# A change to a kernel

A Trainium2 kernel in Tile. Each change is traced through the code before it is run; then its result is given, and at the end why.

## The inputs

From the reference program:

~~~python
D_MODEL = 1024
BATCH = 1
SEQ = 1024
DEPTH = 2
N_MIXERS = 2
N_S5_LAYERS = (DEPTH + 1) // 2
N_ATTN_LAYERS = DEPTH // 2
N_META = 16
GRID_W = 64
HEAD_DIM = 64
N_Q_HEADS = D_MODEL // HEAD_DIM
N_KV_HEADS = N_Q_HEADS // 4
Q_PER_KV = N_Q_HEADS // N_KV_HEADS
QKV_WIDTH = (N_Q_HEADS + 2 * N_KV_HEADS) * HEAD_DIM
QUERY_BLOCK = 128
ROPE_THETA = 10000.0
ROPE_AXIS_DIM = HEAD_DIM // 2
QK_EPS = 1e-6
S5_GROUP_CH = 16
S5_GROUPS = D_MODEL // S5_GROUP_CH
S5_STATE = 64
S5_DT_MIN = 1e-3
S5_DT_MAX = 1e-1
D_FF = -(-8 * D_MODEL // (3 * 256)) * 256
LN_EPS = 1e-5
DEEPNORM_ALPHA = (2.0 * DEPTH) ** 0.25
DEEPNORM_BETA = (8.0 * DEPTH) ** -0.25
kernel_name = "hybrid_s5_gqa_deepnorm_encoder"
~~~

The reference program's inputs, by name, type and shape:

~~~text
x: float32 [1, 1024, 1024]
meta_tokens: float32 [16, 1024]
s5_lambda_re: float32 [1, 2, 64, 64]
s5_lambda_im: float32 [1, 2, 64, 64]
s5_log_dt: float32 [1, 2, 64]
s5_b_re: float32 [1, 2, 64, 64, 16]
s5_b_im: float32 [1, 2, 64, 64, 16]
s5_c_re: float32 [1, 2, 64, 16, 64]
s5_c_im: float32 [1, 2, 64, 16, 64]
s5_d: float32 [1, 1024]
s5_w_glu: float32 [1, 1024, 1024]
s5_w_out: float32 [1, 1024, 1024]
attn_w_qkv: float32 [1, 1024, 1536]
attn_q_gain: float32 [1, 64]
attn_k_gain: float32 [1, 64]
attn_w_out: float32 [1, 1024, 1024]
ffn_w_gate: float32 [2, 1024, 2816]
ffn_w_up: float32 [2, 1024, 2816]
ffn_w_down: float32 [2, 2816, 1024]
ln_gain: float32 [2, 2, 1024]
ln_bias: float32 [2, 2, 1024]
~~~

## The kernel

This version passes the check below. Parts that the changes do not touch are left out, as marked.

~~~python
import math
from contextlib import ExitStack
import concourse.bass as bass
import concourse.tile as tile
from concourse import mybir
from concourse._compat import with_exitstack
from concourse.masks import make_identity
FP32 = mybir.dt.float32
FP32R = mybir.dt.float32r
INT32 = mybir.dt.int32
ACTF = mybir.ActivationFunctionType
ALU = mybir.AluOpType
PSUM = bass.MemoryType.PSUM
L = 1040
D = 1024
# ... lines 16 to 25 stand in the diff
def bc(ap, dim, n):
    a = ap.unsqueeze(dim)
    shape = list(a.shape)
    shape[dim] = n
    return a.to_broadcast(shape)
class Pools:
    def __init__(self, tc):
        self.tc = tc
        self.open = {}
    def __call__(self, name, bufs=1, **kw):
        cm = self.tc.tile_pool(name=name, bufs=bufs, **kw)
        p = cm.__enter__()
        self.open[name] = cm
        return p
    def close(self, *names):
        for n in names:
            self.open.pop(n).__exit__(None, None, None)
    def close_all(self):
        for n in list(self.open)[::-1]:
            self.close(n)
def exp_parts(nc, pool, x, shape, name):
    V = nc.vector
    magic = 1.5 * 2.0 ** 23
    n = pool.tile(shape, FP32, name=name + "n")
    f = pool.tile(shape, FP32, name=name + "f")
    q = pool.tile(shape, FP32, name=name + "q")
    i2 = pool.tile(shape, INT32, name=name + "i")
    e = pool.tile(shape, FP32, name=name + "e")
    em = pool.tile(shape, FP32, name=name + "m")
    p2 = i2.bitcast(FP32)
    ts, stt = V.tensor_scalar, V.scalar_tensor_tensor
    M, AD, SU = ALU.mult, ALU.add, ALU.subtract
    ops = [
        lambda: ts(out=x, in0=x, scalar1=-87.0, scalar2=88.0, op0=ALU.max, op1=ALU.min),
        lambda: ts(out=n, in0=x, scalar1=1.0 / math.log(2.0), scalar2=magic, op0=M, op1=AD),
        lambda: ts(out=n, in0=n, scalar1=magic, scalar2=None, op0=SU),
        lambda: stt(out=f, in0=n, scalar=-0.693359375, in1=x, op0=M, op1=AD),
        lambda: stt(out=f, in0=n, scalar=2.12194440054690583e-4, in1=f, op0=M, op1=AD),
        lambda: ts(out=i2, in0=n, scalar1=127.0, scalar2=2.0 ** 23, op0=AD, op1=M),
        lambda: ts(out=q, in0=f, scalar1=1.0 / 5040.0, scalar2=None, op0=M),
    ]
    for c in (720.0, 120.0, 24.0, 6.0, 2.0, 1.0):
        ops.append(lambda c=c: stt(out=q, in0=q, scalar=1.0 / c, in1=f, op0=AD, op1=M))
    ops += [
        lambda: stt(out=e, in0=q, scalar=1.0, in1=p2, op0=AD, op1=M),
        lambda: V.tensor_tensor(out=q, in0=q, in1=p2, op=M),
        lambda: stt(out=em, in0=p2, scalar=1.0, in1=q, op0=SU, op1=AD),
    ]
    return (e, em), ops
def split_const(x, bits, n):
    out = []
    for _ in range(n - 1):
        m, e = math.frexp(x)
        c = math.ldexp(math.floor(m * 2 ** bits), e - bits)
        out.append(c)
        x -= c
    out.append(x)
    return out
def cmul(nc, out_r, out_i, ar, ai, br, bi, t1, t2, eng=None):
    V = eng or nc.vector
    V.tensor_tensor(out=t1, in0=ar, in1=br, op=ALU.mult)
    V.tensor_tensor(out=t2, in0=ai, in1=bi, op=ALU.mult)
    V.tensor_tensor(out=out_r, in0=t1, in1=t2, op=ALU.subtract)
    V.tensor_tensor(out=t1, in0=ar, in1=bi, op=ALU.mult)
    V.tensor_tensor(out=t2, in0=ai, in1=br, op=ALU.mult)
# ... lines 91 to 103 stand in the diff
    U = Uv(acc)
    tab = P("s5_tab")
    tab2 = P("s5_tab2")
    gp = P("s5_g", bufs=2)
    pw_p = P("s5_pw")
    xin = P("s5_xin", bufs=2)
    p1 = P("s5_in")
    xg_p = P("s5_xg")
    pc = P("s5_pc")
    ldt = pc.tile([64, 2], FP32, name="ldt")
    lre3 = pc.tile([64, 2, 64], FP32, name="lre")
    lim3 = pc.tile([64, 2, 64], FP32, name="lim")
    nc.sync.dma_start(out=lre3, in_=a["s5_lambda_re"][0].rearrange("d g p -> g d p"))
    nc.sync.dma_start(out=lim3, in_=a["s5_lambda_im"][0].rearrange("d g p -> g d p"))
    with nc.allow_non_contiguous_dma(reason="small"):
        nc.scalar.dma_start(out=ldt, in_=a["s5_log_dt"][0].rearrange("d g -> g d"))
    dsr = p1.tile([64, CH], FP32, name="dsr")
    def load_param(x):
        r = p1.tile([128, 2048], FP32, tag="raw", name="raw_" + x)
        for i, part in enumerate(("re", "im")):
            h, src = r[64 * i:64 * i + 64], a[f"s5_{x}_{part}"][0]
            if x == "b":
                nc.sync.dma_start(out=h.rearrange("g (d x) -> g d x", d=2), in_=src.rearrange("d g p c -> g d (p c)"))
            else:
                for d in range(2):
                    nc.sync.dma_start(out=h.rearrange("g (c d p) -> g c d p", c=CH, d=2)[:, :, d, :], in_=src[d])
        return r
    XK = {}
    def load_x(q):
        XK[q] = xin.tile([128, T, 256], FP32, tag="XK", name="XK")
        cs = slice(256 * q, 256 * q + 256)
        nc.sync.dma_start(out=XK[q][2:], in_=a["x"][0, 0:1008, cs].rearrange("(k t) d -> k t d", t=T))
        nc.sync.dma_start(out=XK[q][0:2], in_=a["meta_tokens"][:, cs].rearrange("(k t) d -> k t d", t=T))
    XT = xg_p.tile([128, T, CH], FP32, name="XT")
    load_x(0)
    raw_b = load_param("b")
    load_x(1)
    for k in range(2):
        nc.sync.dma_start(out=XT[64 * k:64 * k + 64],
                          in_=a["x"][0, 1008 + T * k:1008 + T * k + T, :].rearrange("t (g c) -> g t c", c=CH))
    def xg_copy(p, n):
        XG = xg_p.tile([128, 4 * n, T, CH], FP32, tag=f"XG{n}", name="XG", bufs=1 if n > 1 else 2)
        src = XK[p // 4][:, :, 64 * (p % 4):64 * (p % 4) + 64 * n]
        A.copy(out=XG, in_=src.rearrange("k t (g c) -> k g t c", c=CH))
        return XG
    def x_main(p, XG):
        b = bank()
        for j in range(4):
            transpose(b[:, 128 * j:128 * j + 128], XG[:, j].rearrange("k t c -> k (t c)"))
        A.copy(out=U[:, 4 * p:4 * p + 4, 0:128], in_=b.rearrange("p (g k) -> p g k", g=4))
    def x_tail():
        b = bank()
        transpose(b[:, :128], XT.rearrange("p t c -> p (t c)"))
        A.copy(out=U[:, :, 128:130], in_=b[:, :128].rearrange("p (k g) -> p g k", k=2))
    def param_T(x, raw):
        PT = tab.tile([128, 2, G, CH], FP32, name=x + "T")
        for h in range(4):
            b = bank()
            for c4 in range(4):
                c = 4 * h + c4
                transpose(b[:, c4 * 128:c4 * 128 + 128], raw[:, c::CH] if x == "b" else raw[:, c * 128:c * 128 + 128])
            A.copy(out=PT[:, :, :, 4 * h:4 * h + 4], in_=b.rearrange("p (c i g) -> p i g c", c=4, g=G))
        return PT[:, 0], PT[:, 1]
    load_x(2)
    raw_c = load_param("c")
    nc.sync.dma_start(out=dsr, in_=a["s5_d"][0].rearrange("(g c) -> g c", c=CH))
    load_x(3)
    A.preload_act_table_set("silu_and_others")
    shp = [64, 128]
    magic = 1.5 * 2.0 ** 23
    t = {n: pc.tile(shp, FP32, name=n) for n in
         ("xr", "th", "kk", "sn", "sh", "cm", "nr", "t1", "t2", "rden")}
    lre = lre3.rearrange("g d p -> g (d p)")
    lim = lim3.rearrange("g d p -> g (d p)")
    dt_, ops = exp_parts(nc, pc, ldt, [64, 2], "dt")
    for o in ops:
        o()
    for src, dst in ((lre3, t["xr"]), (lim3, t["th"])):
        V.tensor_tensor(out=dst.rearrange("g (d p) -> g d p", d=2), in0=src, in1=bc(dt_[0], 2, 64), op=ALU.mult)
    (mag, em), ops = exp_parts(nc, pc, t["xr"], shp, "mg")
    th, kk = t["th"], t["kk"]
    red = [
        lambda: V.tensor_scalar(out=kk, in0=th, scalar1=1.0 / (2.0 * math.pi), scalar2=magic, op0=ALU.mult, op1=ALU.add),
        lambda: V.tensor_scalar(out=kk, in0=kk, scalar1=magic, scalar2=None, op0=ALU.subtract),
    ]
    for c in split_const(2.0 * math.pi, 9, 4):
        red.append(lambda c=c: V.scalar_tensor_tensor(out=th, in0=kk, scalar=-c, in1=th, op0=ALU.mult, op1=ALU.add))
    red.append(lambda: V.tensor_scalar(out=th, in0=th, scalar1=-3.1415925, scalar2=3.1415925, op0=ALU.max, op1=ALU.min))
    red.append(lambda: A.activation(out=t["sh"], in_=th, func=ACTF.Sin, scale=0.5))
    red.append(lambda: A.activation(out=t["sn"], in_=th, func=ACTF.Sin))
    red.append(lambda: V.tensor_tensor(out=t["t1"], in0=lre, in1=lre, op=ALU.mult))
    red.append(lambda: V.tensor_tensor(out=t["t2"], in0=lim, in1=lim, op=ALU.mult))
    red.append(lambda: V.tensor_tensor(out=t["t1"], in0=t["t1"], in1=t["t2"], op=ALU.add))
    red.append(lambda: V.reciprocal(out=t["rden"], in_=t["t1"]))
    XG0 = xg_copy(0, 4)
    for i in range(max(len(red), len(ops))):
        for lst in (red, ops):
            if i < len(lst):
                lst[i]()
    for p in range(4):
        x_main(p, XG0[:, 4 * p:4 * p + 4])
    AC = pc.tile([64, 4, 128], FP32, name="AC")
    cm, nr, sh, sn, t1, t2, rden = (t[n] for n in ("cm", "nr", "sh", "sn", "t1", "t2", "rden"))
    V.scalar_tensor_tensor(out=cm, in0=sh, scalar=-2.0, in1=sh, op0=ALU.mult, op1=ALU.mult)
    V.tensor_tensor(out=AC[:, 1], in0=mag, in1=sn, op=ALU.mult)
    V.scalar_tensor_tensor(out=nr, in0=cm, scalar=1.0, in1=em, op0=ALU.add, op1=ALU.mult)
    V.tensor_tensor(out=nr, in0=nr, in1=cm, op=ALU.add)
    V.tensor_scalar(out=AC[:, 0], in0=nr, scalar1=1.0, scalar2=None, op0=ALU.add)
    u1 = pc.tile(shp, FP32, name="u1")
    u2 = pc.tile(shp, FP32, name="u2")
    V.tensor_tensor(out=t1, in0=nr, in1=lre, op=ALU.mult)
    V.tensor_tensor(out=t2, in0=AC[:, 1], in1=lim, op=ALU.mult)
    V.tensor_tensor(out=u1, in0=AC[:, 1], in1=lre, op=ALU.mult)
    V.tensor_tensor(out=u2, in0=nr, in1=lim, op=ALU.mult)
    V.tensor_tensor(out=t1, in0=t1, in1=t2, op=ALU.add)
    V.tensor_tensor(out=u1, in0=u1, in1=u2, op=ALU.subtract)
    V.tensor_tensor(out=AC[:, 2], in0=t1, in1=rden, op=ALU.mult)
    V.tensor_tensor(out=AC[:, 3], in0=u1, in1=rden, op=ALU.mult)
    acT = pw_p.tile([128, 4, G], FP32, name="acT")
# ... lines 223 to 232 stand in the diff
    PO.memset(PW[:, 0, 0], 1.0)
# ... lines 234 to 239 stand in the diff
        x_main(4 + p, XG1[:, 4 * p:4 * p + 4])
    for n in (1, 2, 4):
        s1 = w1[:, :n * G].rearrange("p (n g) -> p n g", g=G)
        s2 = w2[:, :n * G].rearrange("p (n g) -> p n g", g=G)
# ... lines 244 to 250 stand in the diff
        parts = [(rs, src[rs, 0, sl], src[rs, 1, sl]) for rs, sl in ((fw, sf), (bw, sb))]
        for rs, re, im in parts:
            eng.tensor_tensor(out=dst[1][rs], in0=re, in1=im, op=ALU.add)
            eng.tensor_tensor(out=dst[2][rs], in0=im if sign > 0 else re, in1=re if sign > 0 else im, op=ALU.subtract)
        yield
        for rs, re, im in parts:
            A.copy(out=dst[0][rs], in_=re)
    for _ in tables(V, G3, PW, slice(8, 0, -1), slice(1, 9), 1):
        pass
    Cr, Ci = param_T("c", raw_c)
    dsk = tab.tile([CH, G], FP32, name="dsk")
    b = bank()
    transpose(b[:CH, :G], dsr)
    A.copy(out=dsk, in_=b[:CH, :G])
    Cs = tab.tile([128, G, CH], FP32, name="Cs")
    xs_p = P("s5_xs", side="right")
    XS = xs_p.tile([128, NK, 2, G], FP32, name="XS")
    PO.memset(XS[:, 0], 0.0)
    NB = 4
    def g_batch(gb):
        gs = slice(NB * gb, NB * gb + NB)
# ... lines 272 to 279 stand in the diff
        V.tensor_tensor(out=k2, in0=k1, in1=k2, op=ALU.subtract)
        V.tensor_tensor(out=k3, in0=k1, in1=k3, op=ALU.add)
        W = gp.tile([128, NB, 2, 128], FP32, tag="W", name="W")
        for c2, src in enumerate((k2, k3)):
            b = bank()
            for j in range(NB):
                transpose(b[:, j * 128:(j + 1) * 128], src[:, j].rearrange("p s c -> p (s c)"))
            A.copy(out=W[:, :, c2, :], in_=b.rearrange("p (g m) -> p g m", g=NB))
        return W
    def x_batch(gb, W):
        for j0 in range(0, NB, 2):
            b = psx.tile([128, 2, 512], FP32, tag="bx", name="bx")
            g = NB * gb + j0
            for j in range(2):
                for c2 in range(2):
                    PE.matmul(b[0:64, j, c2 * NK:c2 * NK + NK - 1], W[:, j0 + j, c2, 0:64], U[:, g + j, 0:NK - 1],
# ... lines 296 to 311 stand in the diff
    def E(c2, g):
        return Eh[2 * g // G][:, c2, g % (G // 2)]
    def e_batch(gb):
        gs = slice(NB * gb, NB * gb + NB)
        g0 = NB * gb % (G // 2)
        q_r, q_s, q_d = (bc(q[:, :, gs].rearrange("p s g -> p g s"), 3, CH) for q in E3)
        c_r, c_i, c_s = (bc(c[:, gs], 2, T) for c in (Cr, Ci, Cs))
        er, ei = (Eh[2 * gb // NG][:, i, g0:g0 + NB] for i in range(2))
        PO.tensor_tensor(out=ek, in0=c_s, in1=q_r, op=ALU.mult)
        PO.tensor_tensor(out=er, in0=c_i, in1=q_s, op=ALU.mult)
        PO.tensor_tensor(out=er, in0=ek, in1=er, op=ALU.subtract)
# ... lines 323 to 341 stand in the diff
        W = Wn
    for q in range(4):
# ... lines 344 to 353 stand in the diff
    A.mul(SB[:, 1, 1], PW[:, 1, 8], -1.0)
    P.close("s5_pw", "s5_g", "s5_tab2")
    Eh[1] = P("s5_e1", side="right").tile([128, 2, G // 2, T, CH], FP32, name="E1")
    rp = P("s5_r")
    TA = rp.tile([128, 2, G], FP32, name="TA")
    TS = rp.tile([128, 2, G], FP32, name="TS")
    def inside(gb):
        gs = slice(NB * gb, NB * gb + NB)
        dI = rp.tile([CH, NB, CH], FP32, tag="dI", name="dI")
        PO.tensor_tensor(out=dI, in0=bc(ident[:CH, :CH], 1, NB), in1=bc(dsk[:, gs], 2, CH), op=ALU.mult)
        yield 2
        b = bank()
        for j in range(NB):
            g = NB * gb + j
            for c2, src in enumerate((Br, Bi)):
                for d in range(2):
                    r = slice(64 * d, 64 * d + 64)
                    PE.matmul(b[32 * d:32 * d + CH, j * 128:(j + 1) * 128], src[r, g],
                              E(c2, g)[r].rearrange("p s c -> p (s c)"), start=(c2 == 0), stop=(c2 == 1))
        yield 6
        Z = rp.tile([CH, NB, 2 * T - 1, CH], FP32, tag="Z", name="Z", bufs=2)
        bv = b[:64].rearrange("p (g s c) -> p g s c", g=NB, s=T)
        f0 = rp.tile([CH, NB, CH], FP32, tag="f0", name="f0")
        A.copy(out=f0, in_=bv[0:16, :, 0, :])
        A.copy(out=Z[:, :, 0:T, :], in_=bv[32:48])
        A.copy(out=Z[:, :, T:, :], in_=bv[0:16, :, 1:T, :])
        PO.tensor_tensor(out=dI, in0=dI, in1=f0, op=ALU.add)
        PO.tensor_tensor(out=Z[:, :, T - 1, :], in0=Z[:, :, T - 1, :], in1=dI, op=ALU.add)
        yield 8
        M0 = rp.tile([128, NB, 128], FP32, tag="M0", name="M0", bufs=2)
        Zf = Z.rearrange("p g s c -> p g (s c)")
        for t in range(T):
            o = (T - 1 - t) * CH
            nc.sync.dma_start(out=M0[CH * t:CH * t + CH], in_=Zf[:, :, o:o + 128])
        yield Y_AT
        banks = []
        for j0 in range(0, NB, 2):
            b = bank()
            for j in range(2):
                PE.matmul(b[:, j * NK:(j + 1) * NK], M0[:, j0 + j], U[:, NB * gb + j0 + j, :], start=True, stop=True)
            banks.append(b)
        yield Y_AT + 3
        for j0, b in zip(range(0, NB, 2), banks):
            g = NB * gb + j0
            A.copy(out=U[:, g:g + 2, :], in_=b[:, :2 * NK].rearrange("p (g k) -> p g k", g=2))
    def swap(lo, hi):
        n = hi - lo
        t = bank().rearrange("p (k c g) -> p k c g", c=2, g=G)[64:, :n]
        m0, m1 = NK - hi, NK - lo
        A.copy(out=t, in_=XS[64:, lo:hi])
        yield
        for cs, cp in [(slice(0, 2), A.copy)] if lo else [(slice(0, 1), A.copy), (slice(1, 2), V.tensor_copy)]:
            cp(out=XS[64:, lo:hi, cs], in_=XS[64:, m1 - 1:m0 - 1 if m0 else None:-1, cs])
            cp(out=XS[64:, m0:m1, cs], in_=t[:, ::-1, cs])
    work = {}
    cuts = [65, 61, 57, 53, 49, 45, 41, 37, 33, 29, 25, 21, 17, 13, 10, 7, 4, 0]
    sw = [(lo, hi) for hi, lo in zip(cuts, cuts[1:])]
    begun = []
    IN = {}
    def inputs(i):
        n = min(4, NK - i)
        t = psc.tile([128, 4, 2, G], FP32, tag="in", name="IN", bufs=2)
        A.copy(out=t[:, :n], in_=XS[:, i:i + n])
        for k in range(n):
            IN[i + k] = t[:, k]
# ... lines 419 to 427 stand in the diff
            if i >= work[gb][1]:
                at = next(work[gb][0], None)
# ... lines 430 to 436 stand in the diff
        V.tensor_tensor(out=TA, in0=SB[:, 0], in1=st, op=ALU.mult)
        V.tensor_tensor(out=TB, in0=SB[:, 1], in1=st, op=ALU.mult)
        V.tensor_tensor(out=TS, in0=TA, in1=bi, op=ALU.add)
        V.tensor_tensor(out=nx, in0=TS, in1=TB[:, ::-1], op=ALU.add)
        if sw and len(begun) < 2 and i > NK // 2:
            begun.append((sw[0][0], swap(*sw.pop(0))))
            next(begun[-1][1])
        while begun and NK - 1 - begun[0][0] <= i - 1:
            next(begun.pop(0)[1], None)
    for gb in list(work):
        for _ in work.pop(gb)[0]:
            pass
    P.close("s5_r", "s5_tab")
    split = late()
    y_p = P("s5_y", bufs=2)
    assert not sw and len(begun) == 1
    next(begun.pop()[1], None)
    ys = {}
    for ft in range(KT):
        for g0 in range(8 * ft, 8 * ft + 8, 2):
            b = bank()
            for j in range(2):
                g = g0 + j
                for c2 in range(2):
                    PE.matmul(b[:, j * NK:(j + 1) * NK], E(c2, g).rearrange("p s c -> p (s c)"), XS[:, :, c2, g],
                              start=(c2 == 0), stop=(c2 == 1))
            V.tensor_tensor(out=U[:, g0:g0 + 2, :], in0=U[:, g0:g0 + 2, :],
                            in1=b[:, :2 * NK].rearrange("p (g k) -> p g k", g=2), op=ALU.add)
        for _ in range({1: 2, 7: 1}.get(ft, 0)):
            split()
        if ft % 2:
            dst = ydram[(ft - 1) * 128:(ft + 1) * 128].rearrange("(g c) t k -> t c g k", c=CH)
            for t in range(T):
                eng = nc.gpsimd if t % 4 == 3 else nc.sync
                eng.dma_start(out=dst[t], in_=U[16 * t:16 * t + 16, 8 * ft - 8:8 * ft + 8, :])
            if ft < LATE_FT:
                for f in (ft - 1, ft):
# ... lines 474 to 480 stand in the diff
    return y
def gelu(nc, acc, y, ft):
    nc.scalar.activation(out=acc[:, ft, :].rearrange("p (k t) -> p t k", t=T), in_=y, func=ACTF.Gelu)
def Uv(acc):
    return acc.rearrange("p f (g k) -> p (f g) k", k=NK)
class Weights:
    def __init__(self, nc, n_units, n_raw):
        self.nc, self.nu, self.nr = nc, n_units, n_raw
        self.src = []
        self.centre = {}
        self.on_pool = set()
        self.raw = []
        self.unit = []
        self.free = []
        self.base = 0
        self.limit = 10 ** 6
    def add(self, src, shape):
        self.src.append((src, shape))
        self.free.append(False)
        return len(self.src) - 1
    def dma(self):
        while len(self.raw) < min(len(self.src), len(self.unit) + self.nr):
            src, shape = self.src[len(self.raw)]
            r = self.rp.tile([128, 1024], FP32, tag="raw", name="raw")
            if len(shape) == 2:
                r3 = r.rearrange("p (a b) -> p a b", a=shape[0])
                self.nc.sync.dma_start(out=r3, in_=src)
            else:
                self.nc.sync.dma_start(out=r, in_=src)
            self.raw.append(r)
    def split(self):
        n = len(self.unit)
        self.dma()
        r = self.raw[n]
        u = self.up[(n - self.base) % self.nu // (self.nu // 2)].tile([128, 2, 1024], FP32R, tag="unit", name="unit")
        A, V = self.nc.scalar, self.nc.vector
        c = self.centre.get(n, False)
        if c is None:
            m = self.rp.tile([128, 1], FP32, tag="mean", name="mean")
            A.activation(out=u[:, 1], in_=r, func=ACTF.Copy, scale=-1.0 / 1024, accum_out=m)
            c = m
        if c is False:
            A.copy(out=u[:, 0], in_=r)
            E = self.nc.gpsimd if n in self.on_pool else V
            E.tensor_tensor(out=u[:, 1], in0=r, in1=u[:, 0].bitcast(FP32), op=ALU.subtract)
        else:
            w = 1024 // c.shape[1]
            for i in range(c.shape[1]):
                x = slice(w * i, w * i + w)
                A.activation(out=u[:, 0, x], in_=r[:, x], func=ACTF.Identity, bias=c[:, i:i + 1])
                V.scalar_tensor_tensor(out=u[:, 1, x], in0=r[:, x], scalar=c[:, i:i + 1], in1=u[:, 0, x].bitcast(FP32),
                                       op0=ALU.add, op1=ALU.subtract)
        self.unit.append(u)
        self.dma()
    def tick(self):
        n = len(self.unit)
        if n < min(len(self.src), self.limit) and (n < self.nu or self.free[n - self.nu]):
            self.split()
    def get(self, n):
        while len(self.unit) <= n:
            assert len(self.unit) < self.nu or self.free[len(self.unit) - self.nu], (len(self.unit), n)
# ... lines 542 to 557 left out
class Net:
    def __init__(self, nc, tc, P, a):
        self.nc, self.tc, self.P, self.a = nc, tc, P, a
        self.bg = []
        self.ln_s = {}
    def group_done(self, work=HALF, tick=True):
        if tick:
            self.w.tick()
        for it in list(self.bg):
            it[1] -= work
            while it in self.bg and it[1] <= 0:
                self.bg_step(it)
    def bg_step(self, it):
        try:
            it[1] += next(it[0])
        except StopIteration:
            self.bg.remove(it)
    def start(self, gen, key):
        it = [gen, 0, key]
        self.bg.append(it)
        self.bg_step(it)
        return it
    def flush(self, key):
        for it in list(self.bg):
            while it[2] == key and it in self.bg:
                self.bg_step(it)
    def bank(self, name="bk"):
        return self.ps.tile([128, 512], FP32, tag="b", name=name)
# ... lines 586 to 594 left out
    def rstd(self, v, eps, n, pool):
        A, V = self.nc.scalar, self.nc.vector
        y = pool.tile([128, 348], FP32, tag="y", name="rs_y", bufs=2)[:, :n]
        u = pool.tile([128, 348], FP32, tag="u", name="rs_u", bufs=2)[:, :n]
        A.activation(out=y, in_=v, func=ACTF.Ln, bias=eps)
        A.activation(out=y, in_=y, func=ACTF.Exp, scale=-0.5)
        A.activation(out=u, in_=y, func=ACTF.Square)
        V.scalar_tensor_tensor(out=u, in0=v, scalar=eps, in1=u, op0=ALU.add, op1=ALU.mult)
        V.scalar_tensor_tensor(out=u, in0=u, scalar=3.0, in1=y, op0=ALU.subtract, op1=ALU.mult)
        return u
    def ln_square(self, t, o, on_dve=False):
# ... lines 606 to 612 left out
        if o > 1:
            (nc.vector if on_dve else nc.gpsimd).tensor_tensor(out=part, in0=part, in1=sq, op=ALU.add)
    def layer_norm(self, tok, ln, last=False, save=None):
        nc = self.nc
        V, A, PE, PO = nc.vector, nc.scalar, nc.tensor, nc.gpsimd
# ... lines 618 to 622 left out
        yield (3,3,3)[tok] if ln == 1 else 3.0
        v = self.bank()[:, :n]
# ... lines 625 to 630 left out
        def finish(k):
            if not last:
                V.scalar_tensor_tensor(out=self.Hl[:, k, t0:t0 + n], in0=x[k], scalar=bias(k),
                                       in1=self.Hh[:, k, t0:t0 + n].bitcast(FP32), op0=ALU.add, op1=ALU.subtract)
        for k in range(KT):
# ... lines 636 to 640 left out
            if k % 2:
                yield 1.8
        finish(KT - 2)
        finish(KT - 1)
        def residual():
            yield (20.,20.,20.)[tok] if ln == 1 else 28.0
            sz = tp.tile([128, 348], FP32, tag="s", name="lnz", bufs=2)[:, :n]
            for k in range(1, KT):
                PO.tensor_tensor(out=sz, in0=x[0] if k == 1 else sz, in1=x[k], op=ALU.add)
                yield 0.9
            yield 4.0
            mz = self.bank()[:, :n]
            PE.matmul(mz, self.ones, sz, start=True, stop=True)
            for k in range(KT):
                b = self.bias_c[:, 8 * ln + k:8 * ln + k + 1]
                V.scalar_tensor_tensor(out=x[k], in0=x[k], scalar=b, in1=mz, op0=ALU.add, op1=ALU.subtract)
                yield 0.9
# ... lines 658 to 662 left out
    def split(self, k, t0, n):
        x = self.acc[:, k, t0:t0 + n]
        h = self.Hh[:, k, t0:t0 + n]
        self.nc.scalar.copy(out=h, in_=x)
# ... lines 667 to 670 left out
    def terms(self, units, j, tok):
        t0, n = TOK[tok]
        out = []
        for k in range(KT):
            u = self.w.get(units[k // 4])
            c = (k % 4) * 256 + j * 128
            out.append((u[:, 0, c:c + 128], u[:, 1, c:c + 128], self.Hh[:, k, t0:t0 + n], self.Hl[:, k, t0:t0 + n]))
        return out
    def add_square(self, wt, c0):
        v = wt.rearrange("(k p) n -> p k n", p=128)
        return [self.w.add(v[:, 4 * h:4 * h + 4, c0:c0 + 256], (4, 256)) for h in range(2)]
    def linear(self, pairs, evac, after=None, tail=1, phases=None):
        np_ = len(pairs)
        seq = []
        if phases:
            banks = {}
            for n, (prepare, ks) in enumerate(phases):
                prepare(ks)
                for t in range(3):
                    for j in range(2):
                        if n == 0:
                            banks[j, t] = self.bank()[:, :TOK[t][1]]
# ... lines 693 to 704 left out
        for i, j, t, end in seq:
            b = self.bank()[:, :TOK[t][1]]
# ... lines 707 to 713 left out
    def ffn(self, i, units, ln, last=False, save=None):
        nc = self.nc
        V, A = nc.vector, nc.scalar
        n_ch = NF // 2
        def gate_up(c, gt, f, t):
            ug, uu, _ = units[c]
# ... lines 720 to 722 left out
            bg = self.bank()[:, :n]
            self.prod(bg, self.terms(ug, f, t))
            self.group_done()
            bu = self.bank()[:, :n]
# ... lines 727 to 731 left out
            A.copy(out=gh, in_=sg)
            V.tensor_tensor(out=gt[:, 1, f, t0:t0 + n], in0=sg, in1=gh.bitcast(FP32), op=ALU.subtract)
            self.group_done()
        def down(c, gt, t):
# ... lines 736 to 739 left out
            for o in range(KT):
                b = self.bank()[:, :n]
                tm = []
                for f in range(2):
                    u = self.w.get(ud[f])
                    tm.append((u[:, 0, o * 128:(o + 1) * 128], u[:, 1, o * 128:(o + 1) * 128],
# ... lines 746 to 748 left out
                if c == 0:
                    V.scalar_tensor_tensor(out=x, in0=x, scalar=ALPHA, in1=b, op0=ALU.mult, op1=ALU.add)
                else:
                    V.tensor_tensor(out=x, in0=x, in1=b, op=ALU.add)
# ... lines 753 to 772 left out
    def rope(self, b, t, dst, gcol, rmat, wait=3.0):
        nc = self.nc
        V, A, PE = nc.vector, nc.scalar, nc.tensor
# ... lines 776 to 779 left out
        A.copy(out=raw, in_=b)
        A.activation(out=sq, in_=b, func=ACTF.Square)
        yield wait
        ms = self.bank()[:, :n]
        PE.matmul(ms, self.blk, sq, start=True, stop=True)
        ro = self.bank()[:, :n]
        PE.matmul(ro, rmat, raw, start=True, stop=True)
        u = self.rstd(ms, self.eps_qk, n, tp)
        V.scalar_tensor_tensor(out=raw, in0=raw, scalar=gcol, in1=self.cos[:, t0:t0 + n], op0=ALU.mult, op1=ALU.mult)
        V.tensor_tensor(out=sq, in0=self.sin[:, t0:t0 + n], in1=ro, op=ALU.mult)
        V.tensor_tensor(out=raw, in0=raw, in1=sq, op=ALU.add)
        V.scalar_tensor_tensor(out=dst, in0=raw, scalar=-0.5, in1=u, op0=ALU.mult, op1=ALU.mult)
    def attention(self, rest_v, free):
        nc, P = self.nc, self.P
        V, A, PE, PO = nc.vector, nc.scalar, nc.tensor, nc.gpsimd
        acc, lp = self.acc, self.ln_p
        kps = [P("a_k0", side="right")]
        qp = P("a_q", bufs=3, side="right")
# ... lines 798 to 802 left out
        def rows(par):
            return slice(64 * par, 64 * par + 64)
        def mask_rows(KB):
            PO.memset(KB[64:66, :L].bitcast(FP32), 0.0)
            PO.memset(KB[64:66, L:].bitcast(FP32), MASK)
        def k_stack(j):
# ... lines 809 to 813 left out
            for t0, n in TOK:
                ts = slice(t0, t0 + n)
                A.copy(out=KA[rows(par), ts], in_=k[:, ts])
                yield
                V.tensor_tensor(out=KA[rows(1 - par), ts], in0=k[:, ts], in1=KA[rows(par), ts].bitcast(FP32), op=ALU.subtract)
                yield
            A.copy(out=KA[:, L:], in_=KA[:, :TP - L].bitcast(FP32))
            nc.sync.dma_start(out=KB[:64].bitcast(FP32), in_=KA[rows(par)].bitcast(FP32))
            yield
        def v_stack(j):
            v = self.vf[:, :, 64 * j:64 * j + 64]
            VA = VAs[j] = vp.tile([128, KBS, 128], FP32R, tag="VA", name="VA")
            for n, ks in ((KB_N, slice(0, 4)), (KB_N, slice(4, KBS - 1)), (nkey(KBS - 1), slice(KBS - 1, KBS))):
                A.copy(out=VA[:n, ks, :64], in_=v[:n, ks])
                yield
                PO.tensor_tensor(out=VA[:n, ks, 64:], in0=v[:n, ks], in1=VA[:n, ks, :64].bitcast(FP32), op=ALU.subtract)
                yield
        def q_pair(h):
# ... lines 832 to 834 left out
            for t0, n in TOK:
                ts = slice(t0, t0 + n)
                A.copy(out=QH[:, ts], in_=q[:, ts])
                yield
                PO.tensor_tensor(out=QL[:, ts], in0=q[:, ts], in1=QH[:, ts].bitcast(FP32), op=ALU.subtract)
                yield
            pairs[h // 2] = (QH, QL)
        def q_stack(h):
# ... lines 843 to 845 left out
            PO.memset(QB[64:66].bitcast(FP32), 1.0)
# ... lines 847 to 851 left out
        def first():
# ... lines 853 to 858 left out
            PO.memset(QB[64:66].bitcast(FP32), 1.0)
            A.copy(out=KA[rows(0), :L], in_=k)
            V.tensor_copy(out=QA[rows(0)], in_=q)
            V.tensor_copy(out=QA[rows(1)], in_=q)
            A.copy(out=KB[:64, :L], in_=k)
            V.tensor_tensor(out=KA[rows(1), :L], in0=k, in1=KA[rows(0), :L].bitcast(FP32), op=ALU.subtract)
            V.tensor_tensor(out=QB[:64], in0=q, in1=QA[rows(0)].bitcast(FP32), op=ALU.subtract)
            A.copy(out=KA[:, L:], in_=KA[:, :TP - L].bitcast(FP32))
            A.copy(out=KB[:64, L:], in_=KB[:64, :TP - L].bitcast(FP32))
            qs[0] = (QA, QB)
        def rem_stack(j):
            RA = sp.tile([128, 128], FP32R, tag="RA", name="RA", bufs=1)
            RB = sp.tile([66, 128], FP32R, tag="RB", name="RB", bufs=1)
            PO.memset(RA[:, 64:].bitcast(FP32), 0.0)
            PO.memset(RB[:64, 64:].bitcast(FP32), 0.0)
            PO.memset(RB[64:66].bitcast(FP32), 1.0)
            va, vb = (x[:, :64].rearrange("p (a b n) -> p a b n", a=2, b=2) for x in (RA, RB))
            for hp in range(2):
                q = acc[rows(hp), 2 * j:2 * j + 2, 256 * NP:]
                for r in range(2):
                    A.copy(out=va[rows(r), :, hp], in_=q)
# ... lines 880 to 896 left out
        def scores(k):
# ... lines 898 to 900 left out
            for t in range(3):
                ks = slice(348 * t, 348 * t + 348)
# ... lines 903 to 907 left out
            k.P = k.u.P[k.i] = pp.tile([128, TP], FP32, tag="P", name="P", bufs=4)
            A.activation(out=k.P.rearrange("p (t n) -> p t n", t=3), in_=k.S[:, :, :348], func=ACTF.Exp, bias=k.mx, accum_out=k.l)
        def norm(k):
            V.reciprocal(out=k.l, in_=k.l)
            PO.tensor_scalar(out=k.P, in0=k.P, scalar1=k.l, scalar2=1.0, op0=ALU.mult, op1=ALU.mult)
        def kts(s):
            return range(2 * s, min(2 * s + 2, KBS))
        def turn(u, s):
# ... lines 916 to 923 left out
        def high(u, s):
            m, w, n, full = part(u, s)
            u.ph[s] = pp.tile([128, n], FP32R, tag=f"ph{n}", name="ph", bufs=full)
            A.copy(out=u.ph[s][:m, :w], in_=u.t[s][:m, :w])
# ... lines 928 to 940 left out
        def out_lo(u):
            u.tmp = lp.tile([128, 348], FP32, tag="sq", name="tmp", bufs=4)[:64, :u.w]
            A.copy(out=u.tmp, in_=u.o[64:, :u.w])
        def out(u):
            tmp = u.tmp
            if u.p < NP:
                x = acc[rows(u.h % 2), u.h // 2, 256 * u.p:256 * u.p + 256]
                V.tensor_tensor(out=x, in0=u.o[:64, :u.w], in1=tmp, op=ALU.add)
                return
            o, t4 = (x.rearrange("p (a b n) -> p a b n", a=2, b=2) for x in (u.o[:64, :u.w], tmp))
            for hp in range(2):
                x = acc[rows(hp), 2 * u.j:2 * u.j + 2, 256 * NP:]
                V.tensor_tensor(out=x, in0=o[:, :, hp], in1=t4[:, :, hp], op=ALU.add)
        def run(gen):
            for _ in gen:
                pass
# ... lines 957 to 960 left out
        P.close("ps")
        kps.append(P("a_k1"))
# ... lines 963 to 965 left out
        ps_s = P("ps_s", bufs=2, space=PSUM)
        ps_t = P("ps_t", bufs=2, space=PSUM)
# ... lines 968 to 982 left out
        def piece():
            while extra:
                try:
                    next(extra[0])
# ... lines 987 to 990 left out
        for n, u in enumerate(units):
# ... lines 992 to 996 left out
            turn(u, 0)
# ... lines 998 to 1000 left out
            turn(u, 1)
# ... lines 1002 to 1011 left out
            turn(u, 2)
# ... lines 1013 to 1023 left out
            turn(u, 3)
            low(u, 2)
            turn(u, 4)
# ... lines 1027 to 1040 left out
            if p == 1 and h % 4 < 2 and u.j + 1 < 4:
                extra.append((k_stack, v_stack)[h % 4](u.j + 1))
            if p == 2 and h + 2 < NH:
                if h % 2 == 0:
                    while extra and (h + 2) // 2 not in pairs:
# ... lines 1046 to 1052 left out
        P.close("ps_t", "ps_s", "a_p", "a_s", "a_v", "a_k1", "a_q", "a_k0")
        self.ps = P("ps", bufs=8, space=PSUM)
def whole(nc, tc, a, out):
    P = Pools(tc)
    N = Net(nc, tc, P, a)
    V, A, PE, PO = nc.vector, nc.scalar, nc.tensor, nc.gpsimd
    dr = P("dram", space=bass.MemoryType.DRAM)
    xdram = dr.tile([D, T, NK], FP32, name="xdram")
    xres = dr.tile([D, L], FP32, name="xres")
    hres = dr.tile([D, L], FP32, name="hres")
    ydram = dr.tile([D, T, NK], FP32, name="ydram")
# ... lines 1064 to 1068 left out
    PO.memset(N.ones, 1.0 / D)
    N.eps_ln = con.tile([128, 1], FP32, name="eps_ln")
    PO.memset(N.eps_ln, LN_EPS)
    N.eps_qk = con.tile([128, 1], FP32, name="eps_qk")
    PO.memset(N.eps_qk, QK_EPS)
# ... lines 1074 to 1079 left out
    def ffn_units(i):
        r = []
        for c in range(NF // 2):
            ug = N.add_square(a["ffn_w_gate"][i], 256 * c)
            uu = N.add_square(a["ffn_w_up"][i], 256 * c)
            ud = [w.add(a["ffn_w_down"][i][(2 * c + f) * 128:(2 * c + f + 1) * 128, :], (1024,)) for f in range(2)]
            w.centre.update({n: None for n in ud})
            r.append((ug, uu, ud))
# ... lines 1088 to 1106 left out
    PO.memset(N.blk, 0.0)
    for i in range(2):
        PO.memset(N.blk[64 * i:64 * i + 64, 64 * i:64 * i + 64], 1.0 / 64)
    N.ps = P("ps", bufs=8, space=PSUM)
# ... lines 1111 to 1115 left out
    w.up.append(P("w_unit1", bufs=NU // 2))
    N.ln_p = P("ln", bufs=2, side="right")
    def open_small():
        N.tmp = P("tmp", bufs=3, side="right")
    open_small()
    yst = P("yst", bufs=2, side="right")
    rowp = P("rows", bufs=2, side="right")
# ... lines 1123 to 1135 left out
    def small():
        smr = rowp.tile([68, 128], FP32, name="smr", bufs=1)
        rpm = rowp.tile([128, 128], FP32, name="rpm", bufs=1)
        yield 12.0
# ... lines 1140 to 1145 left out
        yield 3.0
        b = N.bank()
        PE.transpose(b[:, :66], smr[:66], ident[:66, :66])
        V.tensor_copy(out=N.small, in_=b[:, :66])
        yield 3.0
        PE.matmul(b[:, 128:160], N.ones, N.small[:, 32:64], start=True, stop=True)
        bm = rowp.tile([128, 4], FP32, name="bm", bufs=1)
        V.tensor_reduce(out=bm, in_=b[:, 128:160].rearrange("p (l k) -> p l k", k=KT), axis=mybir.AxisListType.X, op=ALU.add)
        V.tensor_tensor(out=N.bias_c.rearrange("p (l k) -> p l k", k=KT),
                        in0=N.small[:, 32:64].rearrange("p (l k) -> p l k", k=KT), in1=bc(bm, 2, KT), op=ALU.subtract)
        V.tensor_scalar(out=N.small[:, :32], in0=N.small[:, :32], scalar1=-0.5, scalar2=None, op0=ALU.mult)
        V.tensor_scalar(out=N.small[:, 64:65], in0=N.small[:, 64:65], scalar1=0.125, scalar2=None, op0=ALU.mult)
        V.tensor_scalar(out=rq, in0=rpm, scalar1=N.small[:, 64:65], scalar2=None, op0=ALU.mult)
        V.tensor_scalar(out=rk, in0=rpm, scalar1=N.small[:, 65:66], scalar2=None, op0=ALU.mult)
    def centre_x():
        yield 6.0
        sx = yst.tile([128, T, NK], FP32, tag="sx", name="sx", bufs=1)
        ys = [load_y(nc.sync, yst, xdram, k) for k in range(2)]
        for k in range(KT):
            yield 3.5
            if k:
                PO.tensor_tensor(out=sx, in0=ys[0] if k == 1 else sx, in1=ys[k], op=ALU.add)
                ys.append(load_y(nc.sync, yst, xdram, (k + 1) % KT))
        ys.append(load_y(nc.sync, yst, xdram, 1))
        yield 8.0
        sf = sx.rearrange("p t k -> p (t k)")
        for t0, n in TOK:
            b = N.bank()[:, :n]
            PE.matmul(b, N.ones, sf[:, t0:t0 + n], start=True, stop=True)
            A.copy(out=sf[:, t0:t0 + n], in_=b)
        for k in range(KT):
            yield 2.6
            xn = yst.tile([128, T, NK], FP32, tag="xn", name="xn", bufs=1).rearrange("p t k -> p (t k)")
            PO.tensor_tensor(out=xn.rearrange("p (k t) -> p t k", t=T), in0=ys[KT + k], in1=sx, op=ALU.subtract)
            nc.gpsimd.dma_start(out=xres[128 * k:128 * k + 128], in_=xn)
            if k + 2 < KT:
                ys.append(load_y(nc.sync, yst, xdram, k + 2))
# ... lines 1183 to 1185 left out
        A.activation(out=sg, in_=b, func=ACTF.Sigmoid)
        x = acc[:, o, t0:t0 + n]
        V.tensor_tensor(out=x, in0=x, in1=sg, op=ALU.mult)
# ... lines 1189 to 1196 left out
    def res_evac(o, t, b):
        t0, n = TOK[t]
        x = acc[:, o, t0:t0 + n]
        V.scalar_tensor_tensor(out=x, in0=x, scalar=ALPHA, in1=b, op0=ALU.mult, op1=ALU.add)
# ... lines 1201 to 1205 left out
    def row_means(wt, units, pool, name, wait, pace):
# ... lines 1207 to 1210 left out
        def gen():
            yield wait
            rows = []
            for k in range(KT + 1):
                if k < KT:
                    rows.append(pool.tile([128, 1024], FP32, tag="rows", name="rows"))
# ... lines 1217 to 1220 left out
                yield pace
# ... lines 1222 to 1225 left out
    N.linear(glu, glu_evac, after=resplit(xres), phases=[(glu_phase, (k, k + 1)) for k in range(0, KT, 2)])
    for key in ("small", "centre", "sout"):
        N.flush(key)
    P.close("rows", "yst")
    N.linear(sout, res_evac, after=lambda t: N.start(N.layer_norm(t, 0), ("ln", t)), tail=2)
    N.gt_p = P("gt", side="right")
    rowp = P("rows", bufs=2, side="right")
# ... lines 1233 to 1235 left out
    P.close("rows")
    P.close("gt")
    P.close("tmp")
    kvp = P("kv", side="right")
    kfp = P("kf", side="right")
    N.kf = kfp.tile([128, 2, L], FP32, name="kf")
    N.vf = kvp.tile([128, KBS, 256], FP32, name="vf")
    tabp = P("ropetab", side="right")
# ... lines 1244 to 1257 left out
    def values(kt, us):
        n = KB_N if kt < KBS - 1 else L - KB_N * (KBS - 1)
        b = N.bank()
        tm = []
        ks = slice(KB_N * kt, KB_N * kt + n)
        for k in range(KT):
            u = w.get(us[k // 4])
            c = (k % 4) * 256
            tm.append((N.Hh[:, k, ks], N.Hl[:, k, ks], u[:, 0, c:c + 256], u[:, 1, c:c + 256]))
        N.prod(b[:n, :256], tm)
        A.copy(out=N.vf[:n, kt, :], in_=b[:n, :256])
    A.preload_act_table_set("natural_log_exp_and_others")
    for t in range(3):
        flush_ln(t)
        for j in range(2):
            b = N.bank()[:, :TOK[t][1]]
# ... lines 1274 to 1282 left out
    P.close("w_unit1")
# ... lines 1284 to 1290 left out
    def free():
# ... lines 1292 to 1294 left out
        P.close("H")
    N.attention(rest, free)
    w.limit = len(w.src)
    P.close("ropetab", "kf", "kv")
    w.up.append(P("w_unit1", bufs=NU // 2))
# ... lines 1300 to 1303 left out
    N.linear(aout, res_evac, after=lambda t: N.start(N.layer_norm(t, 2), ("ln", t)), tail=2)
    N.gt_p = P("gt", side="right")
    N.ffn(1, f1, 3, last=True)
    outp = P("outp", bufs=3, side="right")
    for t in range(3):
# ... lines 1309 to 1311 left out
        while c0 < t0 + n:
            m = min(128, t0 + n - c0)
            ot = outp.tile([128, D], FP32, tag="ot", name="ot")
            for h in range(2):
                b = N.bank()
                for f in range(4):
                    PE.transpose(b[:m, f * 128:(f + 1) * 128], acc[:, 4 * h + f, c0:c0 + m], ident)
                if h:
                    A.copy(out=ot[:m, 512:], in_=b[:m])
# ... lines 1321 to 1345 left out
def kernel(**inputs):
    import numpy as _np
    import concourse.bacc as _bacc
    from concourse.bass_utils import run_bass_kernel_spmd as _run
# ... lines 1350 to 1362 left out
~~~

## The check

Each version is built for the chip and then run in the instruction-level simulator with its race detector on. The run must end, and the outputs must be finite and agree with the reference within bounds. A version can fail by a data race, a semaphore race, a deadlock, NaN or inf, wrong values, a read of memory that it has not written, or a refusal by the build. The simulator fills memory that was never written with NaN and refuses most reads of bytes that still belong to an earlier tile. Tile gives a tile its slot at its first write; tiles of one tag take their slots in the order in which the code first writes them, while other ready work may be reordered; a deadlock over slots is found when the kernel is built.

## Change 1, to the kernel above

~~~diff
--- before.py
+++ after.py
@@ -16,10 +16,9 @@
 KT = 8
 G = 64
 LATE_FT = 4
-EARLY = 4
 Y_AT = 18
 X_AT, E_AT = 2, 10
-E_PACE, L_PACE = 7.9, 6.2
+E_PACE, L_PACE, L_AT = 6.0, 6.2, 10
 CH = 16
 T = 8
 NK = L // T
@@ -91,13 +90,10 @@
     V.tensor_tensor(out=out_i, in0=t1, in1=t2, op=ALU.add)
 def s5_phase(nc, tc, P, a, ident, acc, xres, ydram, late):
     V, A, PE, PO = nc.vector, nc.scalar, nc.tensor, nc.gpsimd
-    ps = [P("s5_ps", bufs=3, space=PSUM)]
-    psx = P("s5_psx", space=PSUM)
-    pst = P("s5_pst", space=PSUM)
-    turn = [0]
+    ps = P("s5_ps", bufs=4, space=PSUM)
+    psx = P("s5_psx", bufs=2, space=PSUM)
     def bank(name="b"):
-        turn[0] += 1
-        return ps[turn[0] % 5 // 3 if len(ps) > 1 else 0].tile([128, 512], FP32, tag="b", name=name)
+        return ps.tile([128, 512], FP32, tag="b", name=name)
     def transpose(out, x):
         n = x.shape[0]
         PE.transpose(out, x, ident[:n, :n])
@@ -223,10 +219,6 @@
     b = bank()
     for k in range(4):
         transpose(b[:, k * 64:k * 64 + 64], AC[:, k, :])
-    Br, Bi = param_T("b", raw_b)
-    x_tail()
-    Hs = tab2.tile([128, G, CH], FP32, name="Hs")
-    PO.tensor_tensor(out=Hs, in0=Br, in1=Bi, op=ALU.add)
     w1 = pw_p.tile([128, 512], FP32, name="w1")
     w2 = pw_p.tile([128, 512], FP32, name="w2")
     PW = pw_p.tile([128, 2, 9, G], FP32, name="PW")
@@ -234,6 +226,10 @@
     PO.memset(PW[:, 1, 0], 0.0)
     V.tensor_copy(out=PW[:, :, 1], in_=b[:, :128].rearrange("p (k g) -> p k g", k=2))
     A.copy(out=acT, in_=b[:, :256].rearrange("p (k g) -> p k g", k=4))
+    Br, Bi = param_T("b", raw_b)
+    x_tail()
+    Hs = tab2.tile([128, G, CH], FP32, name="Hs")
+    PO.tensor_tensor(out=Hs, in0=Br, in1=Bi, op=ALU.add)
     P.close("s5_pc")
     XG1 = xg_copy(4, 4)
     for p in range(4):
@@ -244,7 +240,7 @@
         cmul(nc, PW[:, 0, n + 1:2 * n + 1], PW[:, 1, n + 1:2 * n + 1],
              PW[:, 0, 1:n + 1], PW[:, 1, 1:n + 1],
              bc(PW[:, 0, n], 1, n), bc(PW[:, 1, n], 1, n), s1, s2)
-    G3 = [tab2.tile([128, T, G], FP32, name="G0")] + [pst.tile([128, T, G], FP32, name=f"G{i}") for i in (1, 2)]
+    G3 = [tab2.tile([128, T, G], FP32, name=f"G{i}") for i in range(3)]
     E3 = [tab.tile([128, T, G], FP32, name=f"E{i}") for i in range(3)]
     fw, bw = slice(0, 64), slice(64, 128)
     def tables(eng, dst, src, sf, sb, sign):
@@ -272,8 +268,7 @@
         shp = [128, NB, T, CH]
         q_r, q_s, q_d = (bc(q[:, :, gs].rearrange("p s g -> p g s"), 3, CH) for q in G3)
         h_r, h_i, h_s = (bc(h[:, gs], 2, T) for h in (Br, Bi, Hs))
-        k1 = pst.tile(shp, FP32, tag="k1", name="k1")
-        k2, k3 = (gp.tile(shp, FP32, tag=f"k{i}", name=f"k{i}") for i in (2, 3))
+        k1, k2, k3 = (gp.tile(shp, FP32, tag=f"k{i}", name=f"k{i}") for i in range(3))
         V.tensor_tensor(out=k1, in0=h_s, in1=q_r, op=ALU.mult)
         V.tensor_tensor(out=k2, in0=h_i, in1=q_s, op=ALU.mult)
         V.tensor_tensor(out=k3, in0=h_r, in1=q_d, op=ALU.mult)
@@ -296,16 +291,16 @@
                               start=True, stop=True)
                     PE.matmul(b[64:128, j, c2 * NK:c2 * NK + NK - 1], W[:, j0 + j, c2, 64:128], U[:, g + j, NK - 1:0:-1],
                               start=True, stop=True)
-            for c2 in range(2):
-                A.copy(out=XS[:, 1:NK, c2, g:g + 2],
-                       in_=b[:, :, c2 * NK:c2 * NK + NK - 1].rearrange("p g k -> p k g"))
+            A.copy(out=XS[:, 1:NK, :, g:g + 2],
+                   in_=b[:, :, :2 * NK].rearrange("p g (c k) -> p k c g", c=2)[:, :NK - 1])
     PC = pw_p.tile([128, 2, T, G], FP32, name="PC")
     s1 = w1.rearrange("p (n g) -> p n g", g=G)
     s2 = w2.rearrange("p (n g) -> p n g", g=G)
     def out_side():
-        PO.tensor_tensor(out=Cs, in0=Cr, in1=Ci, op=ALU.add)
-        cmul(nc, PC[:, 0], PC[:, 1], PW[:, 0, 0:8], PW[:, 1, 0:8], bc(acT[:, 2], 1, T), bc(acT[:, 3], 1, T), s1, s2, eng=PO)
-        yield from tables(PO, E3, PC, slice(0, 8), slice(7, None, -1), -1)
+        cmul(nc, PC[:, 0], PC[:, 1], PW[:, 0, 0:8], PW[:, 1, 0:8], bc(acT[:, 2], 1, T), bc(acT[:, 3], 1, T), s1, s2)
+        for _ in tables(V, E3, PC, slice(0, 8), slice(7, None, -1), -1):
+            pass
+        V.tensor_tensor(out=Cs, in0=Cr, in1=Ci, op=ALU.add)
     NG = G // NB
     ek = tab.tile([128, NB, T, CH], FP32, name="ek")
     Eh = {}
@@ -323,19 +318,18 @@
         PO.tensor_tensor(out=ei, in0=c_r, in1=q_d, op=ALU.mult)
         PO.tensor_tensor(out=ei, in0=ei, in1=ek, op=ALU.subtract)
     W = g_batch(0)
-    side = out_side()
     for gb in range(NG):
         p = 8 + gb - X_AT
         if 8 <= p < NG:
             x_main(p, nxg)
-        if gb in (1, 6):
-            next(side, None)
         if gb == E_AT:
             P.close("s5_xg", "s5_in", "s5_xin")
             Eh[0] = P("s5_e0", side="right").tile([128, 2, G // 2, T, CH], FP32, name="E0")
-            for b in range(EARLY):
-                e_batch(b)
-        Wn = g_batch(gb + 1) if gb + 1 < NG else None
+        if gb + 1 < NG:
+            Wn = g_batch(gb + 1)
+        else:
+            Wn = None
+            out_side()
         if 7 <= p < NG - 1:
             nxg = xg_copy(p + 1, 1)
         x_batch(gb, W)
@@ -344,10 +338,9 @@
         dst = xres[q * 256:q * 256 + 256].rearrange("(g c) t k -> t c g k", c=CH)
         for t in range(T):
             nc.sync.dma_start(out=dst[t], in_=U[16 * t:16 * t + 16, 16 * q:16 * q + 16, :])
-    P.close("s5_pst", "s5_psx")
-    ps.append(P("s5_ps2", bufs=2, space=PSUM))
+    P.close("s5_psx")
     psc = P("s5_psc", space=PSUM)
-    SBT = psc.tile([128, 3, 2, G], FP32, name="SB")
+    SBT = psc.tile([128, 4, 2, G], FP32, name="SB")
     SB, TB = SBT[:, :2], SBT[:, 2]
     A.copy(out=SB[:, 0], in_=bc(PW[:, 0, 8], 1, 2))
     A.copy(out=SB[:, 1, 0], in_=PW[:, 1, 8])
@@ -419,9 +412,9 @@
     inputs(2)
     for i in range(2, NK):
         for gb in range(NG):
-            if i == 2 + int(E_PACE * (gb - EARLY)):
+            if i == 2 + int(E_PACE * gb):
                 e_batch(gb)
-            l0 = 3 + int(L_PACE * gb)
+            l0 = L_AT + int(L_PACE * gb)
             if i == l0:
                 work[gb] = [inside(gb), l0]
         for gb in list(work):
@@ -430,7 +423,7 @@
                 if at is None:
                     del work[gb]
                 else:
-                    work[gb][1] = 3 + int(L_PACE * gb) + at
+                    work[gb][1] = L_AT + int(L_PACE * gb) + at
         if i % 4 == 2 and i + 4 < NK:
             inputs(i + 4)
         st, nx, bi = XS[:, i - 1], XS[:, i], IN.pop(i)
@@ -474,7 +467,7 @@
                     ys[f] = load_y(nc.scalar, y_p, ydram, f)
                 for f in (ft - 1, ft):
                     gelu(nc, acc, ys[f], f)
-    P.close("s5_e1", "s5_e0", "s5_xs", "s5_psc", "s5_ps2", "s5_ps", "s5_y")
+    P.close("s5_e1", "s5_e0", "s5_xs", "s5_psc", "s5_ps", "s5_y")
 def load_y(eng, pool, src, ft, tag="y"):
     y = pool.tile([128, T, NK], FP32, tag=tag, name="y", bufs=2 if tag == "y" else 1)
     eng.dma_start(out=y, in_=src[ft * 128:(ft + 1) * 128])
~~~

### Trace

1. Hunks in order.
 - Constants: `EARLY` goes, `E_PACE` 7.9 to 6.0, `L_AT = 10` is new.
 - PSUM pools: `s5_ps` 3 to 4 buffers, `s5_psx` 1 to 2, `s5_pst` and `turn` go.
 - `param_T("b")`, `x_tail`, `Hs` move below the copies out of the AC bank.
 - `G1`, `G2` move from PSUM to `tab2`; `k1` moves to `gp`, tags k0 to k2.
 - `x_batch`: two copies into XS become one.
 - `out_side`: vector engine in place of Pool, no longer a generator, called at the last `gb`; early `e_batch` calls go.
 - `s5_ps2` goes; `SBT` has 4 rows instead of 3.
 - The recurrence uses the new paces; the final close loses `s5_ps2`.

2. PSUM banks. A bank is 512 fp32 per partition. `s5_ps`: 4 tiles of [128, 512] = 4 banks. `s5_psx`: [128, 2, 512] is 2 banks, times 2 = 4. Total 8 of 8. After `P.close("s5_psx")`, `s5_psc` holds SBT (4*2*64 = 512 fp32, exactly one bank) and IN (4*2*64, one bank, bufs=2): 3 banks, total 7. `TB = SBT[:, 2]` keeps its index, and row 3 has no reader. It fits, and no name of a removed pool survives in a printed line: the two close calls drop `s5_pst` and `s5_ps2`.

3. Does the moved `param_T("b")` break an order? The AC bank `b` is now read by `V.tensor_copy(out=PW...)` and `A.copy(out=acT...)` before `param_T` takes its banks. `param_T` binds its own local `b`, so the outer name is not disturbed. `raw_b` and `raw_c` share one slot (`tag="raw"`, bufs=1); `raw_c`'s DMA waits for the last transpose of `raw_b`. That transpose needs only `raw_b`, ident and a bank. None depends on `raw_c`, so no cycle. `Hs` is written before `g_batch(0)`, and `x_tail` fills `U[:, :, 128:130]` before any `x_batch` in code order.

4. The merged copy. `b[:, :, :2 * NK]` is [128, 2, 260]; split with c=2 gives k of 130, reordered to [128, 130, 2, 2], cut to `[:, :NK - 1]`, k = 0..128. Does it read column 129 or 259, which no matmul writes? The matmuls write `c2 * NK : c2 * NK + NK - 1`, that is 0..128 and 130..258. The cut leaves out exactly 129 and 259. The target `XS[:, 1:NK, :, g:g+2]` is [128, 129, 2, 2], with the same k, c, g order as the source. Three free dimensions, 516 elements, under ScalarE's PSUM limit of 4K. Values land as the two old copies placed them.

5. `out_side`. With the `yield from` gone the body contains no yield, so `out_side()` executes when called; this would have been a silent no-op had a yield remained. `tables` is still a generator, and `for _ in tables(...): pass` drains it, including `A.copy(out=dst[0][rs], in_=re)` after its yield. The call occurs at `gb` = 15. Its inputs PW 0..7, acT, Cr, Ci are written earlier; w1 and w2 are free after the power loop; PC belongs to `s5_pw`, closed later. No `e_batch` now precedes it: the `EARLY` calls went, and the first is at i = 2 of the recurrence. So E3 and Cs are written before `e_batch` reads them.

6. Recurrence schedule. `e_batch(gb)` at 2 + 6gb: 2, 8, ..., 92 for gb = 15. `inside(gb)` begins at 10 + int(6.2gb): 10, 16, ..., 103. Its first use of E comes after `yield 2`: 12 for gb 0, 105 for gb 15, after the respective batches. gb 7: E at 44, use at 55. Its last stage, offset 21, is 124 for gb 15, below NK = 130. Every batch is hit once by the equality, because the steps are integers within 2..129. Eh[1] exists before the loop.

7. Bank pressure: could four banks deadlock where five were held? At an `inside` offset near 5.6 the tile `b` is live, and the batch two earlier holds two; two open swaps may hold two more, five in all. A blocked tile needs an earlier tile's release. The swap's release needs later recurrence steps, which read XS, IN, SB, TA, TS and TB, none of them a `s5_ps` tile. The older `inside` tiles are read by copies into f0, Z or U whose inputs are older still. No old release needs a newer bank, so the wait ends.

8. New vector operands. G1, G2 and k1 are now SBUF inputs. The products start at partition 0 on both inputs, and the `tables` slices `[rs]` start at 0 or 64 on both inputs and output, so the Trainium skill's rule on two inputs in different quadrants is met. Transposes read k2 and k3, the second and third tiles, under the same names as before. Tags k0..k2 have two buffers each, and Tile orders the reuse.

9. SBUF space. Growth: G1, G2 are 2048 B each and k1 is 2048 B times 2, 8192 B in all. Peak, with XS open and `s5_pc` closed:
 - tab 8192*2 + 256 + 4096 + 6144 + 2048 = 28928
 - tab2 4096 + 6144 = 10240
 - gp 12288 + 8192 = 20480
 - pw 1024 + 4096 + 4608 + 4096 = 13824
 - xin 16384; s5_in 8256; xg 512 + 8192 + 4096 = 12800
 - XS 130*2*64*4 = 66560.
 Sum 177472. If acc is [128, 8, 1040] it adds 33280, giving 210752. The Trainium skill's SBUF page leaves about 208 KiB, so about 2,100 B remain for constants. ident and ones would take 512 B each, and the two eps tiles 64 with padding: about 1,000 B spare. Whether blk, small, bias_c and the rope matrices are also resident then stands in left-out lines. This stays open with a thin margin.

10. At `E_AT` the close of xg, s5_in and xin frees 37440 B and E0 takes 32768 B, so the peak is not exceeded. After `s5_pw`, `s5_g`, `s5_tab2` close, 44544 B are freed, beside the 4672 B left over from E0's exchange, against E1's 32768 B and the 13312 B of the `s5_r` pool. Closing order is last opened first on each side.

11. Weighing. Values, schedule, slots and PSUM banks agree with the old computation. The riskiest new access is the merged PSUM copy, closed by `[:, :NK - 1]`. The one unresolved fault is a refusal for SBUF space, where the printed sum fits narrowly. The forecast is a pass, with the build's refusal as the main alternative.

Verdict before the run: it passes the check (chance of passing: 75 in 100).

### Result

The version deadlocked.

~~~text
DeadlockException: Deadlock detected!
Tile b_1928 (needed by I-1929, InstTensorCopy from kernel.py::396) is waiting for a slot of tag 'b' (without tag= or offset=, a tile's tag is its name) of pool 's5_ps' (bufs=4); all of that tag's slots are held by b_1871, b_1874, b_1896, b_1907.
If the tiles on a line above must be live at the same time, raise bufs= for their tag or give some of them another tag.
  line 1351, in kernel: with tile.TileContext(nc) as tc:
~~~

## Trying a fix

`b_1928`, first written by I-1929, is the second swap's `t`, requested at i = 67. Counting the calls back, `b_1871` and `b_1874` are the output pair of `inside(6)` (i = 65), `b_1896` is the first swap (66), `b_1907` is the E bank of `inside(9)` (67). Their releasing reads stand later in the code: 68 for the pair, 69 for the swap, 71 for the E bank; all include ScalarE copies, as is the blocked one. `bufs=4` replaced three plus two banks, while `len(begun) < 2` still admits two swaps. Trace step 7 counted five but trusted reordering to free one. A repair must keep the count at four: one swap, one E bank, one pair. Limiting the swaps does so without restoring the second pool.

~~~diff
--- before.py
+++ after.py
@@ -432,5 +432,5 @@
         V.tensor_tensor(out=TS, in0=TA, in1=bi, op=ALU.add)
         V.tensor_tensor(out=nx, in0=TS, in1=TB[:, ::-1], op=ALU.add)
-        if sw and len(begun) < 2 and i > NK // 2:
+        if sw and not begun and i > NK // 2:
             begun.append((sw[0][0], swap(*sw.pop(0))))
             next(begun[-1][1])
~~~

E banks live for offsets 2 to 6 and pairs for 18 to 21, with starts at least 6 steps apart, so neither kind overlaps itself; one swap makes four at most. Swaps begin at 66, 70, 74 and so on, each before its finishing step; the last begins at 127 and stays for the final assert. New risk is small. A race or a space refusal hidden by the deadlock remains the main doubt. Chance of passing: 82 in 100.

The patched version passed the check.

The run confirms that one swap at a time lets the build finish and the values agree; the patched version was not run on a chip. It cures the fault and gives up only the overlap of two swaps. "must keep the count at four" is too strong: the loop holds 4 + 3 of 8 banks, so a one-bank pool could supply a fifth.

## Why change 1 failed

The rule is the builder's: first writes of one tag keep code order, and each needs a free slot. Once all slots of the tag are taken, a request is certain of one if an earlier tile of the tag is emptied before it in the code. Otherwise the build depends on a later release running ahead of the waiting write. That can work, as `load_param("c")` stands before the transposes that empty `raw_b` from their single slot; here it did not. Before the change `s5_ps` and `s5_ps2` held five banks during the recurrence, which covered the peak of five. Which edge keeps the later releases from running ahead of the waiting copy is not printed.

On a chip. The build stops while the instructions are being ordered, so no program exists and nothing reaches a chip.

On a chip. The build stops while the instructions are being ordered, so no program exists and nothing reaches a chip.

The trace in hindsight. Step 7 reached the place and counted "five in all" against four slots, then closed it with "No old release needs a newer bank, so the wait ends." That looked at data dependences only and took for granted that the later releases could run past the waiting copy.

The step also gave no iteration. The overlap it named can occur, since at offset 5.6 the batch two earlier stands near offset 18, but the overlap in this deadlock is with the batch three earlier: starts 47 and 65 differ by 18, so banks taken at 65 are still held at 67. With `len(begun) < 2 and i > NK // 2` starting swaps at 66 and 67, the fifth request could be found before any run.

Step 11 carried the error on: it is false that the slots were settled and that a refusal for SBUF space was "the one unresolved fault".

The SBUF margin left open in step 9 is not a fault: the patched version allocates the same SBUF tiles and builds.

To carry over. When a change cuts the buffers of a shared tag, list by loop trip which tiles are taken and where in the code each is emptied. If the count exceeds the slots and every release is traced after the extra request, do not close it on data dependences alone.
